# A change to a kernel

A Trainium2 kernel in raw Bass. Each change is traced through the code before it is run; then its result is given, and at the end why.

## The inputs

From the reference program:

~~~python
D_MODEL = 1024
BATCH = 1
SEQ = 256
DEPTH = 2
DEC_BATCH = 8
DEC_SEQ = 1
PAST_LEN = 2048
PAGE_SIZE = 128
HEAD_DIM = 64
N_HEADS = D_MODEL // HEAD_DIM
ATTN_WIDTH = N_HEADS * HEAD_DIM
ATTN_SCALE = HEAD_DIM ** -0.5
D_FF = 4 * D_MODEL
RMS_EPS = 1e-6
REL_BUCKETS = 32
REL_MAX_DIST = 2048
DIL_PATTERNS = ((128, 1), (512, 4), (2048, 16))
N_DIL = len(DIL_PATTERNS)
A_Q_BLOCK = 64
A_IN_COLS = N_DIL * 3 * ATTN_WIDTH
NSA_KV_HEADS = 4
NSA_GROUP = N_HEADS // NSA_KV_HEADS
CMP_LEN = 32
CMP_STRIDE = 16
CMP_HIDDEN = 2 * HEAD_DIM
SEL_BLOCK = 64
SEL_TOPK = 16
SEL_FORCE = 1e4
SLIDE_WIN = 512
B_Q_BLOCK = 32
N_KV_BRANCH = 6
N_PAGED = 4
B_IN_COLS = ATTN_WIDTH + N_KV_BRANCH * NSA_KV_HEADS * HEAD_DIM + 3 * N_HEADS
N_LAYERS_A = (DEPTH + 1) // 2
N_LAYERS_B = DEPTH // 2
kernel_name = 'hybrid_dilated_nsa_decoder_step'
_drawn_inputs = setup_inputs
def setup_inputs(seed: int = 0) -> dict:
    key = jax.random.key(seed)
    ks = jax.random.split(key, 24)
    n_pages = PAST_LEN // PAGE_SIZE
    n_used = DEC_BATCH * n_pages
    n_pool = n_used + max(1, n_used // 4)
    def nrm(k, shape, s):
        return jax.random.normal(k, shape, jnp.float32) * s
    inp = {}
    inp['x_prompt'] = nrm(ks[0], (BATCH, SEQ, D_MODEL), 1.0)
    inp['x_sample'] = nrm(ks[1], (DEC_BATCH, DEC_SEQ, D_MODEL), 1.0)
    for g, (window, _) in enumerate(DIL_PATTERNS):
        inp[f'cache_a_win{g}'] = nrm(ks[2 + g], (N_LAYERS_A, DEC_BATCH, min(window, PAST_LEN), 2, N_HEADS, HEAD_DIM), 1.0)
    inp['cache_b_kv'] = nrm(ks[5], (N_LAYERS_B, n_pool, PAGE_SIZE, N_PAGED, NSA_KV_HEADS, HEAD_DIM), 1.0)
    inp['cache_b_win'] = nrm(ks[6], (N_LAYERS_B, DEC_BATCH, min(SLIDE_WIN, PAST_LEN), 2, NSA_KV_HEADS, HEAD_DIM), 1.0)
    inp['page_table'] = jax.random.permutation(ks[7], n_pool)[:n_used].reshape(DEC_BATCH, n_pages).astype(jnp.int32)
    inp['rel_bias'] = nrm(ks[8], (REL_BUCKETS, N_HEADS), 0.5)
    inp['norm_mix'] = 1.0 + nrm(ks[9], (DEPTH, D_MODEL), 0.05)
    inp['norm_mlp'] = 1.0 + nrm(ks[10], (DEPTH, D_MODEL), 0.05)
    inp['norm_final'] = 1.0 + nrm(ks[11], (D_MODEL,), 0.05)
    inp['a_w_in'] = nrm(ks[12], (N_LAYERS_A, D_MODEL, A_IN_COLS), D_MODEL ** -0.5)
    inp['a_w_out'] = nrm(ks[13], (N_LAYERS_A, ATTN_WIDTH, D_MODEL), ATTN_WIDTH ** -0.5)
    inp['b_w_in'] = nrm(ks[14], (N_LAYERS_B, D_MODEL, B_IN_COLS), D_MODEL ** -0.5)
    inp['b_w_out'] = nrm(ks[15], (N_LAYERS_B, ATTN_WIDTH, D_MODEL), ATTN_WIDTH ** -0.5)
    inp['b_phi_pe'] = nrm(ks[16], (N_LAYERS_B, 2, CMP_LEN, HEAD_DIM), 0.5)
    inp['b_phi_w1'] = nrm(ks[17], (N_LAYERS_B, 2, CMP_LEN * HEAD_DIM, CMP_HIDDEN), (CMP_LEN * HEAD_DIM) ** -0.5)
    inp['b_phi_w2'] = nrm(ks[18], (N_LAYERS_B, 2, CMP_HIDDEN, HEAD_DIM), (CMP_HIDDEN / 2) ** -0.5)
    inp['mlp_w_up'] = nrm(ks[19], (DEPTH, D_MODEL, D_FF), D_MODEL ** -0.5)
    inp['mlp_w_down'] = nrm(ks[20], (DEPTH, D_FF, D_MODEL), D_FF ** -0.5)
    return inp
def setup_inputs(seed=0):
    import zlib
    import numpy as np
    out = dict(_drawn_inputs(seed))
    spreads = {}
    factors = {}
    for name, (base, spread) in spreads.items():
        noise = np.random.default_rng([zlib.crc32(name.encode()), seed]).standard_normal(out[name].shape)
        drawn = base * np.exp(spread * noise) if base else spread * noise
        out[name] = jnp.asarray(drawn.astype(out[name].dtype))
    for name, factor in factors.items():
        out[name] = (out[name] * factor).astype(out[name].dtype)
    return out
~~~

## The kernel

This version passes the check below. Parts that the changes do not touch are left out, as marked.

~~~python
from contextlib import ExitStack
import concourse.bass as bass
import numpy as np
from concourse import mybir
F32 = mybir.dt.float32
I32 = mybir.dt.int32
ALU = mybir.AluOpType
ACT = mybir.ActivationFunctionType
AX = mybir.AxisListType
P = 128
D = 1024
DC = D // P
SEQ = 256
RT = SEQ // P
NB = 8
R = SEQ + NB
H = 16
HD = 64
FF = 4 * D
FC = FF // P
SCALE = HD ** -0.5
# ... lines 22 to 25 left out
NG = 3
KVH = 4
GW = KVH * HD
CMP = 15
CMPS = 127
# ... lines 31 to 43 left out
NS = 2
NJ = NB // NS
C_CMP, C_WIN, C_WNEW, C_SEL, C_SNEW, NLB = 0, 127, 639, 640, 2688, 2689
OHQ = 673
CB_G, CB_IMP, CB_HM, CB_NEW, CB_48, CB_3, CB_HA, NCB = 0, 128, 161, 165, 181, 213, 216, 232
# ... lines 49 to 74 left out
    cb = np.zeros((P, NCB), np.float32)
# ... lines 76 to 102 left out
def program(nc, t):
    with ExitStack() as ctx:
        def sb(name, shape, dt=F32):
            return ctx.enter_context(nc.sbuf_tensor(name, shape, dt))
        S = {n: ctx.enter_context(nc.semaphore(n)) for n in SEMS}
# ... lines 108 to 113 left out
        bk = [ctx.enter_context(nc.psum_tensor(f"bank{i}", [P, 512], F32)) for i in range(8)]
        xT = sb("xT", [P, DC, R])
        hT = sb("hT", [P, DC, R])
        oT = sb("oT", [P, DC, R])
# ... lines 118 to 120 left out
        ident = sb("ident", [P, P])
        ones = sb("ones", [P, P])
        bias = sb("bias", [P, H, 2 * P])
        bias_s = sb("bias_s", [P, NSL, H])
        bias_c = sb("bias_c", [P, RT, H, CMP])
# ... lines 126 to 128 left out
        cb = sb("cb", [P, NCB])
# ... lines 130 to 139 left out
        def at(n, off=None, parts=P):
            o = top[0] if off is None else off
            if off is None:
                top[0] += n
            assert o + n <= AREA, (o + n)
            return area[0:parts, o:o + n]
        qT = at(NG * DC * R).rearrange("p (g c r) -> p g c r", g=NG, c=DC)
        kT = at(NG * DC * R).rearrange("p (g c r) -> p g c r", g=NG, c=DC)
# ... lines 148 to 151 left out
        ob_a = at(NS * HD).rearrange("p (t d) -> p t d", t=NS)
        mixes = (cring[:, 0, 2048:2816], cring[:, 0, 3072:3840])
# ... lines 154 to 163 left out
        hT_f = hT.rearrange("p c r -> p (c r)")
        LG = (turned_f[:, 1536:1920], turned_f[:, 0:768], small[:, 128:512], turned_f[:, 768:1536])
        PT = hT_f[:, 0:2 * 768].rearrange("p (i n) -> p i n", i=2)
        diag_a = hT_f[:, 1536:1536 + 2 * P].rearrange("p (i n) -> p i n", i=2)
        smp = cring[:, 0, 0:2 * D].rearrange("p (t h d) -> p t h d", t=NS, h=H)
# ... lines 169 to 176 left out
        qT2 = at(DC * R).rearrange("p (c r) -> p c r", c=DC)
        kvrow = at(RT * 6 * GW).rearrange("p (t n) -> p t n", t=RT)
        kD = at(2 * KVH * SEQ).rearrange("p (k g t) -> p k g t", k=2, g=KVH)
# ... lines 180 to 186 left out
        kcP = at(60)
        vcP = at(GW)
        kTn = at(2 * 2 * NB).rearrange("p (k g b) -> p k g b", k=2, g=2)
        grow = at(RT * 48).rearrange("p (t h k) -> p t h k", t=RT, k=3)
        qz = at(2 * NB * 32).rearrange("p (g b h) -> p g b h", g=2, b=NB)
        w1_off = top[0]
        w1 = at(2 * 2 * 8 * P).rearrange("p (k i s n) -> p k i s n", k=2, i=2, s=8)
        wab = at(2 * 8 * P).rearrange("p (k s n) -> p k s n", k=2, s=8)
        kslot = (cring.rearrange("p i n -> p (i n)"), at(16 * 2 * GW, 0))
        top[0] = w1_off
        LSB = at(NS * NLB).rearrange("p (t n) -> p t n", t=NS)
        kvtmp = oT_f[:, 0:2 * R].rearrange("p (i r) -> p i r", i=2)
        g48 = oT_f[0:48, 0:NS * P].rearrange("p (t j h) -> p t j h", t=NS, j=NJ)
        gT = oT_f[:, 2 * R:3 * R]
        hid = oT_f[:, 0:2 * 508].rearrange("p (k n) -> p k n", k=2)
        blocks = [x.rearrange("p (f r g n) -> p f r g n", f=2, r=2, g=KVH) for x in (turned_f[:, 0:1024], oT_f[:, 1024:2048])]
        steps = [[x.rearrange("p (f g n) -> p f g n", f=2, g=KVH) for x in y] for y in
                 ((turned_f[:, 1024:1536], turned_f[:, 1536:2048]), (at(512, 16 * 2 * GW), at(512, kc_off)))]
        sums = small.rearrange("p (e g n) -> p e g n", e=2, g=KVH)
        PB = hT_f[:, 0:2 * 640].rearrange("p (i n) -> p i n", i=2)
        diag_b = hT_f[:, 1280:1280 + 6 * P].rearrange("p (i k n) -> p i k n", i=2, k=3)
        XTp = turned_f[:, 0:1024].rearrange("p (k s g n) -> p k s g n", k=2, s=8, g=KVH)
        LB = (turned_f[:, 0:272], turned_f[:, 544:1072], turned_f[:, 272:544], turned_f[:, 1072:1600])
        pe_row = small[0:32, 384:512]
        hidp = small[:, 128:128 + 2 * 60].rearrange("p (k n) -> p k n", k=2)
        ohs = mprompt.rearrange("p m k -> p (m k)")[:, 0:OHQ]
        turned_b = bias.rearrange("p h k -> p (h k)").rearrange("p (i n) -> p i n", i=NTB)
        prodx = at(2 * 2 * NB * 32, 0).rearrange("p (k g b h) -> p k g b h", k=2, g=2, b=NB)
        PTS = at(NS * 21 * P, 0).rearrange("p (t s n) -> p t s n", t=NS, s=21)
        aux = [NS * 21 * P]
        def aux_at(n, parts=P):
            aux[0] += n
            assert aux[0] <= DC * R + RT * 6 * GW + 2 * KVH * SEQ
# ... lines 220 to 232 left out
        mx2 = small[:, 0:12]
        sm2 = small[:, 12:24]
        rc2 = small[:, 24:36]
# ... lines 236 to 299 left out
        E_X, E_AIN, E_AOUT, E_UP0, E_DN0 = 0, 8, 80, 88, 120
        E_BIN, E_BOUT, E_UP1, E_DN1, E_ALL = 128, 149, 157, 189, 197
# ... lines 302 to 405 left out
        def _(pool):
# ... lines 407 to 458 left out
            U0 = 2 * H
            for u in range(2 * H):
# ... lines 461 to 463 left out
                for k in range(3):
                    ins = nc.gpsimd.tensor_scalar(diag_b[:, u % 2, k, :], ident[:, :], rc2[:, 3 * (u % 4) + k:3 * (u % 4) + k + 1], None, ALU.mult)
# ... lines 466 to 469 left out
        def _(pe):
# ... lines 471 to 501 left out
            def rows(r, src, prompt=True):
                b = bk[2 + r % 2]
                if r >= 2:
                    pe.wait_ge(S["rows_evac"], r - 1)
                for rt in range(RT if prompt else 0):
                    pe.transpose(b[:, rt * P:(rt + 1) * P], src[:, rt * P:(rt + 1) * P], ident[:, :])
                pe.transpose(b[0:NB, SEQ:SEQ + P], src[:, SEQ:R], ident[:, :]).then_inc(S["rows_turned"], 1)
            def tile(blk, half, e, rhs, width=P, bank=None):
                pe.wait_ge(S["gemm_evac"], e - 1)
                for c in range(DC):
                    mm = pe.matmul(bk[half if bank is None else bank][0:width, 0:R], wring[:, blk % NW, c, half * P:half * P + width], rhs[:, c, :],
                                   start=(c == 0), stop=(c == DC - 1))
                return mm
            pe.wait_ge(S["h_ready"], DC)
            pe.wait_ge(S["bias_evac"], 8)
            pe.wait_ge(S["gains_ready"], 1)
            def spread_q(n):
                g, b = n // NB, n % NB
                pe.wait_ge(S["oneh_ready"], 3)
                pe.wait_ge(S["rows_evac"], DC * (g + 1))
# ... lines 522 to 527 left out
            def values_a(q):
                st, x, g = q // 6, q // 3 % 2, q % 3
                a_arrived(pe, NK + q)
                for j in range(NJ):
# ... lines 532 to 542 stand in the diff
                    rows(s - 1, *held)
                kind, g, c = s // 24, s // 8 % 3, s % 8
                held = ((qT[:, g, c, :], kT[:, g, c, :], vtmp[:, s % 2, :])[kind], kind > 0)
                if 10 <= s < 10 + NG * NB:
                    spread_q(s - 10)
                if s == 53:
                    pe.wait_ge(S["smax_in"], 1)
                    pe.transpose(bk[7][:, 0:P], mxa, ident[:, :]).then_inc(S["smax_turned"], 1)
# ... lines 551 to 555 left out
                    pe.matmul(bk[7][:, 2 * P:3 * P], ones[:, :], mxa, start=True, stop=True).then_inc(S["smax_den"], 1)
                if s >= 61:
                    pe.wait_ge(S["pa_ready"], 1)
                    values_a(s - 61)
# ... lines 560 to 575 stand in the diff
                pe.wait_ge(S["probs_ready"], u[0] + 1)
                pe.wait_ge(S["diag_ready"], u[0] + 1)
                at_ = 0
# ... lines 579 to 582 left out
                mm.then_inc(S["probs_turned"], 1)
            def pv_a(u):
                h, qt = u // 2, u % 2
                pe.wait_ge(S["pt_ready"], u + 1)
                if u >= 2:
                    pe.wait_ge(S["o_evac"], u - 1)
                n, e = qt + 1, h % 2
                for j in range(NG * n):
# ... lines 591 to 598 stand in the diff
            for i in range(2 * NS):
                st, x = i // 2, i % 2
                for j in range(NJ):
# ... lines 602 to 604 left out
            for u in range(2 * H):
                if u + 2 < 2 * H:
                    score_a(u + 2)
                n = NG * (u % 2 + 1)
                if u == 1:
                    pe.wait_ge(S["oa_copied"], 1)
# ... lines 611 to 613 left out
            pe.wait_ge(S["oa_mixed"], NS)
# ... lines 615 to 629 left out
            def product(blk0, n_blk, e0, rhs, n):
                for j in range(n_blk):
                    blk = blk0 + j
                    pe.wait_ge(w_landed[blk % NW], 16 * (blk // NW + 1))
                    for half in range(2):
                        tile(blk, half, e0 + 2 * j + half, rhs).then_inc(S["gemm_done"], 1)
# ... lines 636 to 639 left out
            def mlp(layer, blk_up, e_up, blk_dn, e_dn):
                pe.wait_ge(S["h_ready"], DC * (2 * layer + 2))
                with pe.Fori(0, 4) as it:
                    for j in range(4):
                        blk = blk_up + j
# ... lines 645 to 652 left out
                with pe.Fori(0, 4) as nb:
                    for kg in range(4):
                        blk = blk_dn + kg
# ... lines 656 to 696 left out
            pe.transpose(bk[6][:, 0:32], pe_row, ident[0:32, 0:32]).then_inc(S["pe_turned"], 1)
# ... lines 698 to 727 left out
                for f in range(2):
                    mm = pe.matmul(accs[2][:, 0:252], w1[:, k, 1, v + 4 * f, :], d2[:, f, :, 0:63], start=(v + f == 0), stop=(v + f == 4))
                mm.then_inc(S["cg_used"], 1)
# ... lines 731 to 742 stand in the diff
                    held = p if p < 12 else None
                    if p == 13:
                        for k in range(2):
                            for i in range(16):
                                mm = pe.matmul(bk[4 + k][:, 0:60], w1[:, k, i // 8, i % 8, :], XTp[:, k, i % 8, :, i // 8:i // 8 + CMP],
                                               start=(i == 0), stop=(i == 15))
                        mm.then_inc(S["hidp_done"], 1)
                    if p == 16:
                        pe.wait_ge(S["gate_ready"], 1)
                        pe.wait_ge(S["rows_evac"], 84)
# ... lines 753 to 757 left out
                        for g in range(KVH):
                            mm = pe.matmul(bk[7][0:CMP, g * HD:(g + 1) * HD], hidp[:, 1, g * CMP:(g + 1) * CMP], w2[:, 1, :], start=True, stop=True)
                        mm.then_inc(S["kcp_done"], 1)
                    if p == 18:
                        pe.wait_ge(S["gate_diag"], 1)
                        for st in range(NS):
                            mm = pe.matmul(bk[3][:, 3 * st:3 * st + 3], g48[:, st].rearrange("p j h -> p (j h)"), cb[0:48, CB_3:CB_3 + 3],
                                           start=True, stop=True)
                        mm.then_inc(S["gateb_done"], 1)
# ... lines 767 to 785 stand in the diff
                pe.wait_ge(S["pt_ready"], U0 + u + 1)
                if u >= 2:
                    pe.wait_ge(S["o_evac"], U0 + u - 1)
                e = h % 2
                o, pt = bk[6 + u % 2][64 * e:64 * e + 64, 0:P], PB[:, u % 2, :]
                pe.matmul(o, vcP[0:CMP, g * HD:(g + 1) * HD], pt[0:CMP, 0:P], start=True, stop=False)
                for k in range(2):
                    for j in range(n):
# ... lines 794 to 801 stand in the diff
                n = u % 2 + 1
                turn_probs((U0 + u, u), [CMP] + [P] * (2 * n), LB[u % 4], [diag_b[:, u % 2, 0, :]] + [diag_b[:, u % 2, 1, :]] * n + [diag_b[:, u % 2, 2, :]] * n)
                if u:
                    pv_b(u - 1)
            pv_b(2 * H - 1)
            pe.wait_ge(S["o_evac"], 4 * H)
# ... lines 808 to 879 left out
            for st in range(NS):
# ... lines 881 to 893 left out
                for it in v_order[5 * st:5 * st + 5]:
                    arrived(pe, it)
                    src = slot_of(it)
                    for s in range(4):
                        for j in range(NJ):
                            blk = 16 + s if it[0] == "wv" else 4 * it[2] + s
# ... lines 900 to 914 left out
        def _(dve):
            own = [0]
            def link(ins):
                own[0] += 1
                ins.then_inc(S["dve_own"], 1)
                dve.wait_ge(S["dve_own"], own[0])
            for c in range(DC):
                dve.wait_ge(S["gemm_done"], c + 1)
                dve.tensor_copy(xT[:, c, :], bk[c % 2][:, 0:R]).then_inc(S["gemm_evac"], 1)
# ... lines 924 to 946 left out
            for i in range(8):
                dve.wait_ge(S["bias_done"], i + 1)
                dve.tensor_copy(bias[:, :, 32 * i:32 * i + 32], bk[3 + i % 2].rearrange("p (k h) -> p h k", h=H)).then_inc(S["bias_evac"], 1)
# ... lines 950 to 956 left out
            dve.tensor_tensor(nbias[:, :, :], bias_s[:, SL_NEW, :].unsqueeze(1).broadcast_to([P, NB, H]),
                              mnew[:, :].unsqueeze(2).broadcast_to([P, NB, H]), ALU.add).then_inc(S["bias_evac"], 1)
            dve.wait_ge(S["bias_done"], 10)
            for rt in range(RT):
                ins = dve.tensor_tensor(bias_c[:, rt, :, :], bk[6][:, rt * CMP * H:(rt + 1) * CMP * H].rearrange("p (n h) -> p h n", h=H),
                                        mcmp[:, rt, :].unsqueeze(1).broadcast_to([P, H, CMP]), ALU.add)
            ins.then_inc(S["bias_evac"], 1)
            def dots(n):
# ... lines 965 to 972 left out
                dve.tensor_reduce(LA[:, b, g, :], scr.rearrange("p (h d) -> p h d", h=H), AX.X, ALU.add).then_inc(S["qa_read"], 1)
            def logits_new():
                scr = scrs[0]
                dve.wait_ge(S["rows_evac"], 48)
                dve.wait_ge(S["qa_read"], NG * NB)
                link(dve.tensor_tensor(scr, rowq, rowk, ALU.mult))
                link(dve.tensor_reduce(newdot, scr.rearrange("p (h d) -> p h d", h=H), AX.X, ALU.add))
                dve.scalar_tensor_tensor(LA[:, :, 3, :], newdot.unsqueeze(1).broadcast_to([P, NB, H]), SCALE, nbias[:, :, :], ALU.mult, ALU.add)\
                   .then_inc(S["newdot_read"], 1)
                old = LA[:, :, 0:3, :].rearrange("p b s h -> p b (s h)")
                dve.scalar_tensor_tensor(old, old, SCALE, bias_s[:, 0:3, :].rearrange("p s h -> p (s h)").unsqueeze(1).broadcast_to([P, NB, 3 * H]),
# ... lines 984 to 992 stand in the diff
                    dve.wait_ge(S["rows_turned"], s - 1)
                dve.tensor_tensor((qT[:, g, c, :], kT[:, g, c, :], vtmp[:, s % 2, :])[kind], src, y_r, ALU.mult).then_inc(S["gemm_evac"], 1)
                if 2 <= s < 2 + NG:
                    i = 32 * (s - 2)
                    dve.tensor_copy(oneh[i:i + NB], ident[i:i + NB, i:i + NB].unsqueeze(2).broadcast_to([NB, NB, P])).then_inc(S["oneh_ready"], 1)
                if 11 <= s < 11 + NG * NB:
# ... lines 999 to 1001 left out
                if s == 54:
                    dve.wait_ge(S["smax_turned"], 1)
                    link(dve.tensor_reduce(m1, bk[7][:, 0:P], AX.X, ALU.max))
                    dve.tensor_scalar(diag, ident[:, :], m1, None, ALU.mult).then_inc(S["smax_diag"], 1)
                if s == 56:
                    dve.wait_ge(S["smax_bc"], 1)
                    mb = bk[7][:, P:2 * P].rearrange("p (b h) -> p b h", h=H).unsqueeze(2).broadcast_to(per_bh)
                    dve.tensor_tensor(LA, LA, mb, ALU.subtract).then_inc(S["smax_sub"], 1)
                if s == 58:
                    dve.wait_ge(S["smax_exp"], 1)
                    dve.tensor_reduce(mxa, LA.rearrange("p b s h -> p b h s"), AX.X, ALU.add).then_inc(S["smax_sum"], 1)
                if s == 60:
# ... lines 1014 to 1054 stand in the diff
                    evac_o(0, u - 3)
                if u in (5, 9):
                    mix_a(u // 8)
            diag_of(2 * H - 1)
            evac_o(0, 2 * H - 3)
            evac_o(0, 2 * H - 2)
# ... lines 1061 to 1072 left out
            def add_tiles(blk0, n):
                for i in range(DC):
                    dve.wait_ge(S["gemm_done"], done_at(blk0) + i + 1)
                    dve.tensor_tensor(xT[:, i, :], bk[i % 2][:, 0:R], xT[:, i, :], ALU.add).then_inc(S["gemm_evac"], 1)
# ... lines 1077 to 1079 left out
            def mlp(blk_up, e_up, blk_dn, n):
                with dve.Fori(0, 4) as it:
                    for j in range(8):
# ... lines 1083 to 1085 left out
                        dve.wait_ge(S["gemm_done"], done)
                        dve.scalar_tensor_tensor(up_all[:, bass.ds(col, R)], bk[j % 2][:, 0:R], 0.0, y_r, ALU.max, ALU.mult).then_inc(S["gemm_evac"], 1)
                        dve.wait_ge(S["gemm_evac"], evac)
# ... lines 1089 to 1092 left out
                    dve.tensor_tensor(xT[:, i, :], bk[i % 2][:, 0:R], xT[:, i, :], ALU.add).then_inc(S["gemm_evac"], 1)
# ... lines 1094 to 1103 left out
            def taps(m):
# ... lines 1105 to 1108 left out
                ins = dve.tensor_tensor(d2[:, :, :, 0:63], x[:, :, 0, :, 1:64], x[:, :, 1, :, 0:63], ALU.subtract)
                ins.then_inc(S["cg_steps"], 1)
            def hidden_sums(i):
# ... lines 1112 to 1122 left out
                dve.tensor_tensor(sums[:, 1, :, 0:63], a1[:, :, 0:63], sums[:, 1, :, 0:63], ALU.add).then_inc(S["sums_ready"], 1)
# ... lines 1124 to 1131 left out
            for m in range(NCG * NB):
# ... lines 1133 to 1143 left out
                if m % 4 == 0 and m:
                    hidden_sums(m // 4 - 1)
                if m % 4 == 2 and m >= 4:
# ... lines 1147 to 1155 stand in the diff
                    if i >= 2:
                        dve.wait_ge(S["rows_turned"], 72 + i - 1)
                    kind = i // 2
                    if kind in (2, 4):
                        dve.tensor_tensor(kTn[:, kind // 2 - 1, i % 2, :], src[:, SEQ:R], y_r[:, SEQ:R], ALU.mult)
                    for y in range(2 if kind in (0, 1, 2, 4) else 0):
                        for x in range(2):
                            g, half = 2 * (i % 2) + x, src[64 * x:64 * x + 64, 0:SEQ]
# ... lines 1164 to 1169 left out
                    ins = dve.tensor_tensor(kvtmp[:, i % 2, :], src, y_r, ALU.mult)
                else:
                    ins = dve.tensor_tensor(gT[0:48], bk[0][0:48, 0:R], y_r[0:48], ALU.mult)
                ins.then_inc(S["gemm_evac"], 1)
                if i == 15:
                    dve.wait_ge(S["gate_ready"], 1)
                    dve.wait_ge(S["rows_turned"], 84)
                    for st in range(NS):
                        ins = dve.tensor_tensor(g48[:, st], cb[0:48, CB_48:CB_48 + 32].unsqueeze(1).broadcast_to([48, NJ, 32]),
                                                gT[0:48, SEQ + NJ * st:SEQ + NJ * (st + 1)].unsqueeze(2).broadcast_to([48, NJ, 32]), ALU.mult)
                    ins.then_inc(S["gate_diag"], 1)
                if i == 17:
                    dve.wait_ge(S["gate_turned"], 1)
                    dve.tensor_copy(grow.rearrange("p t h k -> p t (h k)"), bk[2][:, 0:96].rearrange("p (t n) -> p t n", t=RT)).then_inc(S["gates_ready"], 1)
# ... lines 1184 to 1186 left out
                    dve.tensor_copy(vcP[0:CMP, :], bk[7][0:CMP, 0:GW]).then_inc(S["kcp_ready"], 1)
                if i == 19:
                    dve.wait_ge(S["gateb_done"], 1)
                    dve.tensor_copy(gS.rearrange("p t k -> p (t k)"), bk[3][:, 0:6]).then_inc(S["gates_ready"], 1)
            def build_qz():
                link(dve.memset(qz.rearrange("p g b h -> p (g b h)"), 0.0))
                for e in range(2):
                    q = qT2[64 * e:64 * e + 64, :, SEQ:R].rearrange("p c b -> p b c")
                    for x in range(2):
                        for gp in range(2):
# ... lines 1197 to 1231 stand in the diff
                    build_qz()
            rc_of(2 * H - 1)
            for u in range(2 * H - 3, 2 * H):
                evac_o(U0, u)
            dve.wait_ge(S["pv_done"], 4 * H)
            dve.wait_ge(S["qb_ready"], 1)
            for k in range(2):
                for gp in range(2):
                    ins = dve.tensor_tensor(prodx[:, k, gp], qz[:, gp], kTn[:, k, gp].unsqueeze(2).broadcast_to([P, NB, 32]), ALU.mult)
            ins.then_inc(S["prod_ready"], 1)
# ... lines 1242 to 1249 left out
            def chain_new():
                dve.wait_ge(S["newb_done"], 1)
                for st in range(NS):
                    for k, c in ((0, C_SNEW), (1, C_WNEW)):
                        dve.scalar_tensor_tensor(LSB[:, st, c:c + 1], bk[6][:, 256 + 2 * st + k:257 + 2 * st + k], SCALE, LSB[:, 1, c:c + 1], ALU.mult, ALU.add)
                    ins = dve.scalar_tensor_tensor(LSB[:, st, 0:CMPS], bk[6][:, st * CMPS:(st + 1) * CMPS], SCALE, LSB[:, 1, 0:CMPS], ALU.mult, ALU.add)
                link(ins)
                for st in range(NS):
                    dve.tensor_reduce(mxb[:, st, 0:1], LSB[:, st, 0:CMPS], AX.X, ALU.max, negate=True).then_inc(S["maxb_ready"], 1)
            def chain_pc():
                dve.wait_ge(S["expb_done"], NS)
                link(dve.reciprocal(rcb[:, :, 0], smb[:, :, 0]))
                for st in range(NS):
                    ins = dve.tensor_scalar(pcn[:, st, :], LSB[:, st, 0:CMPS], rcb[:, st, 0:1], None, ALU.mult)
                ins.then_inc(S["pcn_ready"], 1)
# ... lines 1265 to 1289 left out
            def weigh_s(st):
# ... lines 1291 to 1294 left out
                for k, c, n in ((0, C_CMP, CMPS), (1, C_SEL, 2049), (2, C_WIN, 513)):
                    ins = dve.tensor_scalar(LSB[:, st, c:c + n], LSB[:, st, c:c + n], rcb[:, st, k:k + 1], None, ALU.mult)
                link(ins)
                for k, c in ((0, C_SNEW), (1, C_WNEW)):
                    ins = dve.tensor_scalar(pnx[:, st, k, :], cb[:, CB_NEW + NB * st:CB_NEW + NB * (st + 1)], LSB[:, st, c:c + 1], None, ALU.mult)
# ... lines 1300 to 1333 left out
            def mix_s(st):
# ... lines 1335 to 1337 left out
                dve.tensor_reduce(ob[:, st, :], omix.rearrange("p g d -> p d g"), AX.X, ALU.add).then_inc(S["ob_mixed"], 1)
# ... lines 1339 to 1351 left out
            for c in range(DC):
                dve.scalar_tensor_tensor(hT[:, c, :], xT[:, c, :], gains[:, 32 + c:33 + c], y_r, ALU.mult, ALU.mult).then_inc(S["h_ready"], 1)
        @block.scalar
        def _(act):
            def squares_of(n):
                for c in range(DC):
                    act.wait_ge(S["gemm_evac"], (E_AIN, E_UP0, E_BIN, E_UP1, E_ALL)[n] - DC + c + 1)
                    if c == 7:
                        act.wait_ge(S["sumsq_done"], DC * n + 1)
                    nc.scalar.activation(sq7[:, c % 7, :], xT[:, c, :], ACT.Square).then_inc(S["sq_ready"], 1)
            def norm(n):
                act.wait_ge(S["var_ready"], n + 1)
# ... lines 1364 to 1375 stand in the diff
                    act.wait_ge(S["newdot_read"], 1)
                act.wait_ge(S["rows_turned"], s + 1)
                b = bk[2 + s % 2]
# ... lines 1379 to 1382 left out
                nc.scalar.copy(new[:, c * P:(c + 1) * P], b[0:NB, SEQ:SEQ + P]).then_inc(S["rows_evac"], 1)
                if kind and c == DC - 1:
                    act.wait_ge(S["rows_evac"], s + 1)
# ... lines 1386 to 1392 left out
            for i in range(2 * NS):
                ins = nc.scalar.copy(smp_f[:, 512 * i:512 * i + 512], bk[4 + i][:, :])
            ins.then_inc(S["oa_copied"], 1)
            def copy_pt(u, parts_cols, PTb):
                act.wait_ge(S["probs_turned"], u + 1)
                if u >= 2:
                    act.wait_ge(S["pv_done"], u - 1)
                for parts, bank, c0, n, o in parts_cols:
                    ins = nc.scalar.copy(PTb[0:parts, o:o + n], bk[bank][0:parts, c0:c0 + n])
                ins.then_inc(S["pt_ready"], 1)
# ... lines 1403 to 1412 stand in the diff
            def square(n):
                act.wait_ge(S["sq_turned"], n + 1)
                if n >= NTB:
# ... lines 1416 to 1419 left out
            act.wait_ge(S["pv_done"], 2 * H)
# ... lines 1421 to 1425 left out
            def hidden(i):
# ... lines 1427 to 1432 left out
                nc.scalar.activation(h[:, :, 1:127:2], sums[:, 1, :, 0:63], ACT.Relu, bias=peb[:, k:k + 1]).then_inc(S["hid_ready"], 1)
            for m in range(NCG * NB):
                for h in range(2):
# ... lines 1436 to 1439 left out
                    ins = nc.scalar.copy(*regroup(m, h, 1, 0))
                    if h == 0:
                        nc.scalar.copy(*regroup(m, h, 0, 1))
                        ins = nc.scalar.copy(*regroup(m, h, 1, 1))
                    ins.then_inc(S["cg_copy_a"], 1)
# ... lines 1445 to 1467 left out
            U0 = 2 * H
            def pt_b(u):
# ... lines 1470 to 1474 left out
                for np_, bank, c0, n, o in parts:
                    ins = nc.scalar.copy(PB[0:np_, u % 2, o:o + n], bk[bank][0:np_, c0:c0 + n])
                ins.then_inc(S["pt_ready"], 1)
            for u in range(2 * H):
                act.wait_ge(S["max_ready"], U0 + u + 1)
                n = (u % 2 + 1) * P
                L, o = LB[u % 4], 3 * (u % 4)
                for k, (a, w) in enumerate(((0, CMP), (16, n), (16 + n, n))):
                    ins = nc.scalar.activation(L[:, a:a + w], L[:, a:a + w], ACT.Exp, bias=mx2[:, o + k:o + k + 1], accum_out=sm2[:, o + k:o + k + 1])
# ... lines 1484 to 1552 left out
~~~

## The check

Each version is built for the chip and then run in the instruction-level simulator with its race detector on. The run must end, and the outputs must be finite and agree with the reference within bounds. A version can fail by a data race, a semaphore race, a deadlock, NaN or inf, wrong values, a read of memory that it has not written, or a refusal by the build. The simulator fills memory that was never written with NaN and refuses most reads of bytes that still belong to an earlier tile.

## Change 1, to the kernel above

~~~diff
--- before.py
+++ after.py
@@ -532,11 +532,24 @@
                     mm = pe.matmul(bk[4 + 2 * st + x][32 * j:32 * j + H, :], LA[:, NJ * st + j, g, :], a_slot(NK + q)[:, 512 * j:512 * j + 512],
                                    start=(g == 0), stop=False)
                 mm.then_inc(S["pva_done"], 1)
+            def score_a(u):
+                h, qt = u // 2, u % 2
+                q0, c = HD * (h % 2), h // 2
+                if u >= 2:
+                    pe.wait_ge(S["logits_read"], u - 1)
+                n = (qt + 1) * P
+                for g in range(NG):
+                    out = bk[0][:, g * P:(g + 1) * P] if qt == 0 else (bk[1][:, g * 256:(g + 1) * 256] if g < 2 else bk[2][:, 0:256])
+                    mm = pe.matmul(out, qT[q0:q0 + HD, g, c, qt * P:(qt + 1) * P], kT[q0:q0 + HD, g, c, 0:n], start=True, stop=True)
+                mm.then_inc(S["scores_done"], 1)
             held = None
             for s in range(72):
                 blk, half = s // 2, s % 2
                 if half == 0:
                     pe.wait_ge(w_landed[blk % NW], 16 * (blk // NW + 1))
+                if s == 71:
+                    pe.wait_ge(S["gemm_evac"], E_AIN + 71)
+                    score_a(0)
                 tile(blk, half, E_AIN + s, hT).then_inc(S["gemm_done"], 1)
                 if held is not None:
                     pe.wait_ge(S["gemm_evac"], E_AIN + s)
@@ -560,16 +573,6 @@
             values_a(11)
             pe.wait_ge(S["gemm_evac"], E_AOUT)
             rows(71, *held)
-            def score_a(u):
-                h, qt = u // 2, u % 2
-                q0, c = HD * (h % 2), h // 2
-                if u >= 2:
-                    pe.wait_ge(S["logits_read"], u - 1)
-                n = (qt + 1) * P
-                for g in range(NG):
-                    out = bk[0][:, g * P:(g + 1) * P] if qt == 0 else (bk[1][:, g * 256:(g + 1) * 256] if g < 2 else bk[2][:, 0:256])
-                    mm = pe.matmul(out, qT[q0:q0 + HD, g, c, qt * P:(qt + 1) * P], kT[q0:q0 + HD, g, c, 0:n], start=True, stop=True)
-                mm.then_inc(S["scores_done"], 1)
             def turn_probs(u, widths, src, diags):
                 if u[1] >= 2:
                     pe.wait_ge(S["pt_ready"], u[0] - 1)
@@ -591,8 +594,6 @@
                     mm = pe.matmul(bk[6 + u % 2][64 * e:64 * e + 64, 0:P], V[:, j % n, j // n, h * HD:(h + 1) * HD], PT[:, u % 2, j * P:(j + 1) * P],
                                    start=(j == 0), stop=(j == NG * n - 1))
                 mm.then_inc(S["pv_done"], 1)
-            pe.wait_ge(S["bias_evac"], 10)
-            score_a(0)
             pe.wait_ge(S["rows_evac"], 71)
             score_a(1)
             pe.wait_ge(S["rows_evac"], 72)
@@ -731,12 +732,31 @@
             compressed(2 * NB - 1)
             pe.wait_ge(S["comp_read"], 2 * NB)
             pe.wait_ge(S["h_ready"], 3 * DC)
+            U0 = 2 * H
+            def score_b(u):
+                h, qt = u // 2, u % 2
+                q0, c, g, n = HD * (h % 2), h // 2, h // KVH, (qt + 1) * P
+                if u >= 2:
+                    pe.wait_ge(S["logits_read"], U0 + u - 1)
+                q = qT2[q0:q0 + HD, c, qt * P:(qt + 1) * P]
+                b, o = (bk[0], 16) if qt == 0 else (bk[1], 0)
+                pe.matmul((bk[0] if qt == 0 else bk[2])[:, 0:CMP], q, kcP[q0:q0 + HD, g * CMP:(g + 1) * CMP], start=True, stop=True)
+                for k in range(2):
+                    mm = pe.matmul(b[:, o + k * n:o + (k + 1) * n], q, kD[q0:q0 + HD, k, g, 0:n], start=True, stop=True)
+                mm.then_inc(S["scores_done"], 1)
             held, p = None, 0
             for j in range(11):
                 blk = B_BIN + j
                 pe.wait_ge(w_landed[blk % NW], 16 * (blk // NW + 1))
                 for half in range(2 if j != 6 else 1):
-                    tile(blk, half, E_BIN + p, hT, P if j != 6 else 48, p % 2).then_inc(S["gemm_done"], 1 if j != 6 else 2)
+                    if p == 19:
+                        pe.wait_ge(S["kcp_ready"], 1)
+                    if p == 20:
+                        pe.wait_ge(S["gates_ready"], 1)
+                        pe.wait_ge(S["gemm_evac"], E_BIN + 19)
+                        score_b(0)
+                        score_b(1)
+                    tile(blk, half, E_BIN + p, hT, P if j != 6 else 48, p % 2 if p < 19 else 26 - p).then_inc(S["gemm_done"], 1 if j != 6 else 2)
                     if held is not None:
                         pe.wait_ge(S["gemm_evac"], E_BIN + held + 1)
                         rows(72 + held, kvtmp[:, held % 2, :])
@@ -767,19 +787,6 @@
                     p += 1
             pe.wait_ge(S["gemm_evac"], E_BOUT)
             pe.wait_ge(S["gates_ready"], 2)
-            pe.wait_ge(S["kcp_ready"], 1)
-            U0 = 2 * H
-            def score_b(u):
-                h, qt = u // 2, u % 2
-                q0, c, g, n = HD * (h % 2), h // 2, h // KVH, (qt + 1) * P
-                if u >= 2:
-                    pe.wait_ge(S["logits_read"], U0 + u - 1)
-                q = qT2[q0:q0 + HD, c, qt * P:(qt + 1) * P]
-                b, o = (bk[0], 16) if qt == 0 else (bk[1], 0)
-                pe.matmul((bk[0] if qt == 0 else bk[2])[:, 0:CMP], q, kcP[q0:q0 + HD, g * CMP:(g + 1) * CMP], start=True, stop=True)
-                for k in range(2):
-                    mm = pe.matmul(b[:, o + k * n:o + (k + 1) * n], q, kD[q0:q0 + HD, k, g, 0:n], start=True, stop=True)
-                mm.then_inc(S["scores_done"], 1)
             def pv_b(u):
                 h, qt = u // 2, u % 2
                 g, n = h // KVH, qt + 1
@@ -794,8 +801,6 @@
                         mm = pe.matmul(o, kvrow[:, j, (3 + 2 * k) * GW + g * HD:(3 + 2 * k) * GW + (g + 1) * HD],
                                        pt[:, (1 + k * n + j) * P:(2 + k * n + j) * P], start=False, stop=(k == 1 and j == n - 1))
                 mm.then_inc(S["pv_done"], 1)
-            score_b(0)
-            score_b(1)
             for u in range(2 * H):
                 if u + 2 < 2 * H:
                     score_b(u + 2)
@@ -984,9 +989,46 @@
                                          ALU.mult, ALU.add).then_inc(S["newdot_read"], 1)
                 dve.wait_ge(S["newdot_read"], 2)
                 dve.tensor_reduce(mxa, LA.rearrange("p b s h -> p b h s"), AX.X, ALU.max).then_inc(S["smax_in"], 1)
+            def evac_o(first, u):
+                h, qt = u // 2, u % 2
+                e = h % 2
+                dve.wait_ge(S["pv_done"], first + u + 1)
+                dve.tensor_copy(oT[64 * e:64 * e + 64, h // 2, qt * P:(qt + 1) * P], bk[6 + u % 2][64 * e:64 * e + 64, 0:P]).then_inc(S["o_evac"], 1)
+            def diag_of(u):
+                dve.wait_ge(S["probs_ready"], u + 1)
+                if u >= 2:
+                    dve.wait_ge(S["probs_turned"], u - 1)
+                link(dve.reciprocal(rc2[:, u % 4:u % 4 + 1], sm2[:, u % 4:u % 4 + 1]))
+                dve.scalar_tensor_tensor(diag_a[:, u % 2, :], ident[:, :], rc2[:, u % 4:u % 4 + 1], ident[:, :], ALU.mult, ALU.mult).then_inc(S["diag_ready"], 1)
+            def mix_a(st):
+                dve.wait_ge(S["oa_copied"], 1)
+                link(dve.tensor_tensor(smp[:, st], smp[:, st], cb[:, CB_HA:CB_HA + H].unsqueeze(2).broadcast_to([P, H, HD]), ALU.mult))
+                dve.tensor_reduce(ob_a[:, st, :], smp[:, st].rearrange("p h d -> p d h"), AX.X, ALU.add).then_inc(S["oa_mixed"], 1)
+            def logits_a(u):
+                h, qt = u // 2, u % 2
+                dve.wait_ge(S["scores_done"], u + 1)
+                dve.wait_ge(S["mix_ready"], h + 1)
+                if u >= 4:
+                    dve.wait_ge(S["probs_turned"], u - 3)
+                L, mix = LG[u % 4], mixes[h % 2]
+                bm = mix.rearrange("p (g k) -> p g k", g=NG)
+                if qt == 0:
+                    ins = dve.scalar_tensor_tensor(L[:, 0:384].rearrange("p (g k) -> p g k", g=NG), bk[0][:, 0:384].rearrange("p (g k) -> p g k", g=NG),
+                                                   SCALE, bm[:, :, P:2 * P], ALU.mult, ALU.add)
+                else:
+                    dve.scalar_tensor_tensor(L[:, 0:512], bk[1][:, :], SCALE, mix[:, 0:512], ALU.mult, ALU.add)
+                    ins = dve.scalar_tensor_tensor(L[:, 512:768], bk[2][:, 0:256], SCALE, mix[:, 512:768], ALU.mult, ALU.add)
+                ins.then_inc(S["logits_read"], 1)
+            def max_a(u):
+                dve.wait_ge(S["logits_read"], u + 1)
+                dve.tensor_reduce(mx2[:, u % 4:u % 4 + 1], LG[u % 4][:, 0:384 * (u % 2 + 1)], AX.X, ALU.max, negate=True).then_inc(S["max_ready"], 1)
             per_bh = [P, NB, 4, H]
             for s in range(72):
                 kind, g, c = s // 24, s // 8 % 3, s % 8
+                if s == 71:
+                    dve.wait_ge(S["rows_evac"], 49)
+                    logits_a(0)
+                    max_a(0)
                 dve.wait_ge(S["gemm_done"], done_at(0) + s + 1)
                 src = bk[s % 2][:, 0:R]
                 if kind == 2 and s >= 50:
@@ -1014,41 +1056,11 @@
                     dve.wait_ge(S["smax_den"], 1)
                     link(dve.reciprocal(rs, bk[7][:, 2 * P:3 * P]))
                     dve.tensor_tensor(LA, LA, rs.rearrange("p (b h) -> p b h", h=H).unsqueeze(2).broadcast_to(per_bh), ALU.mult).then_inc(S["pa_ready"], 1)
-            def evac_o(first, u):
-                h, qt = u // 2, u % 2
-                e = h % 2
-                dve.wait_ge(S["pv_done"], first + u + 1)
-                dve.tensor_copy(oT[64 * e:64 * e + 64, h // 2, qt * P:(qt + 1) * P], bk[6 + u % 2][64 * e:64 * e + 64, 0:P]).then_inc(S["o_evac"], 1)
-            def diag_of(u):
-                dve.wait_ge(S["probs_ready"], u + 1)
-                if u >= 2:
-                    dve.wait_ge(S["probs_turned"], u - 1)
-                link(dve.reciprocal(rc2[:, u % 4:u % 4 + 1], sm2[:, u % 4:u % 4 + 1]))
-                dve.scalar_tensor_tensor(diag_a[:, u % 2, :], ident[:, :], rc2[:, u % 4:u % 4 + 1], ident[:, :], ALU.mult, ALU.mult).then_inc(S["diag_ready"], 1)
-            def mix_a(st):
-                dve.wait_ge(S["oa_copied"], 1)
-                link(dve.tensor_tensor(smp[:, st], smp[:, st], cb[:, CB_HA:CB_HA + H].unsqueeze(2).broadcast_to([P, H, HD]), ALU.mult))
-                dve.tensor_reduce(ob_a[:, st, :], smp[:, st].rearrange("p h d -> p d h"), AX.X, ALU.add).then_inc(S["oa_mixed"], 1)
-            dve.wait_ge(S["rows_evac"], 49)
             for u in range(2 * H):
-                h, qt = u // 2, u % 2
-                dve.wait_ge(S["scores_done"], u + 1)
-                dve.wait_ge(S["mix_ready"], h + 1)
-                if u >= 4:
-                    dve.wait_ge(S["probs_turned"], u - 3)
-                L, mix = LG[u % 4], mixes[h % 2]
-                bm = mix.rearrange("p (g k) -> p g k", g=NG)
-                if qt == 0:
-                    ins = dve.scalar_tensor_tensor(L[:, 0:384].rearrange("p (g k) -> p g k", g=NG), bk[0][:, 0:384].rearrange("p (g k) -> p g k", g=NG),
-                                                   SCALE, bm[:, :, P:2 * P], ALU.mult, ALU.add)
-                else:
-                    dve.scalar_tensor_tensor(L[:, 0:512], bk[1][:, :], SCALE, mix[:, 0:512], ALU.mult, ALU.add)
-                    ins = dve.scalar_tensor_tensor(L[:, 512:768], bk[2][:, 0:256], SCALE, mix[:, 512:768], ALU.mult, ALU.add)
-                ins.then_inc(S["logits_read"], 1)
                 if u:
+                    logits_a(u)
                     diag_of(u - 1)
-                dve.wait_ge(S["logits_read"], u + 1)
-                dve.tensor_reduce(mx2[:, u % 4:u % 4 + 1], L[:, 0:384 * (qt + 1)], AX.X, ALU.max, negate=True).then_inc(S["max_ready"], 1)
+                    max_a(u)
                 if u == 3:
                     dve.wait_ge(S["rows_stored"], 16 * 12)
                 if u >= 3:
@@ -1147,9 +1159,43 @@
                     compressed(m // 4 - 1)
             hidden_sums(2 * NB - 1)
             compressed(2 * NB - 1)
+            U0 = 2 * H
+            def rc_of(u):
+                h, qt = u // 2, u % 2
+                dve.wait_ge(S["probs_ready"], U0 + u + 1)
+                sm, rc = sm2[:, 3 * (u % 4):3 * (u % 4) + 3], rc2[:, 3 * (u % 4):3 * (u % 4) + 3]
+                link(dve.tensor_scalar(rc, sm, 1e-30, None, ALU.max))
+                link(dve.reciprocal(rc, rc))
+                dve.tensor_tensor(rc, rc, grow[:, qt, h, :], ALU.mult).then_inc(S["rc_ready"], 1)
+            def logits_b(u):
+                h, qt = u // 2, u % 2
+                n = (qt + 1) * P
+                dve.wait_ge(S["scores_done"], U0 + u + 1)
+                if u >= 4:
+                    dve.wait_ge(S["probs_turned"], U0 + u - 3)
+                L = LB[u % 4]
+                dve.scalar_tensor_tensor(L[:, 0:CMP], (bk[0] if qt == 0 else bk[2])[:, 0:CMP], SCALE, bias_c[:, qt, h, :], ALU.mult, ALU.add)
+                b, o = (bk[0], 16) if qt == 0 else (bk[1], 0)
+                bm = bias[:, h, 256 - n:256].unsqueeze(1).broadcast_to([P, 2, n])
+                L2 = L[:, 16:16 + 2 * n].rearrange("p (k n) -> p k n", k=2)
+                dve.scalar_tensor_tensor(L2, b[:, o:o + 2 * n].rearrange("p (k n) -> p k n", k=2), SCALE, bm, ALU.mult, ALU.add).then_inc(S["logits_read"], 1)
+            def max_b(u):
+                n = (u % 2 + 1) * P
+                L = LB[u % 4]
+                L2 = L[:, 16:16 + 2 * n].rearrange("p (k n) -> p k n", k=2)
+                dve.wait_ge(S["logits_read"], U0 + u + 1)
+                mx = mx2[:, 3 * (u % 4):3 * (u % 4) + 3]
+                dve.tensor_reduce(mx[:, 0:1], L[:, 0:CMP], AX.X, ALU.max, negate=True)
+                link(dve.tensor_reduce(mx[:, 1:3], L2, AX.X, ALU.max, negate=True))
+                dve.tensor_scalar(mx[:, 0:1], mx[:, 0:1], 1e29, None, ALU.min).then_inc(S["max_ready"], 1)
             for i in range(21):
+                if i == 20:
+                    dve.wait_ge(S["mix_ready"], H + 1)
+                    logits_b(0)
+                    max_b(0)
+                    rc_of(0)
                 dve.wait_ge(S["gemm_done"], done_at(B_BIN) + i + 1 + (i >= 12))
-                src = bk[i % 2][:, 0:R]
+                src = bk[i % 2 if i < 19 else 26 - i][:, 0:R]
                 if i > 12:
                     ins = dve.tensor_tensor(qT2[:, i - 13, :], src, y_r, ALU.mult)
                 elif i < 12:
@@ -1197,35 +1243,12 @@
                             c = 4 * gp + 2 * x
                             ins = dve.tensor_copy(qz[64 * x:64 * x + 64, gp, :, 0:H].rearrange("p b (c e) -> p b c e", e=2)[:, :, c:c + 2, e], q[:, :, c:c + 2])
                 ins.then_inc(S["qb_ready"], 1)
-            U0 = 2 * H
-            def rc_of(u):
-                h, qt = u // 2, u % 2
-                dve.wait_ge(S["probs_ready"], U0 + u + 1)
-                sm, rc = sm2[:, 3 * (u % 4):3 * (u % 4) + 3], rc2[:, 3 * (u % 4):3 * (u % 4) + 3]
-                link(dve.tensor_scalar(rc, sm, 1e-30, None, ALU.max))
-                link(dve.reciprocal(rc, rc))
-                dve.tensor_tensor(rc, rc, grow[:, qt, h, :], ALU.mult).then_inc(S["rc_ready"], 1)
-            dve.wait_ge(S["gemm_evac"], E_BOUT)
-            dve.wait_ge(S["mix_ready"], H + 1)
             for u in range(2 * H):
-                h, qt = u // 2, u % 2
-                n = (qt + 1) * P
-                dve.wait_ge(S["scores_done"], U0 + u + 1)
-                if u >= 4:
-                    dve.wait_ge(S["probs_turned"], U0 + u - 3)
-                L = LB[u % 4]
-                dve.scalar_tensor_tensor(L[:, 0:CMP], (bk[0] if qt == 0 else bk[2])[:, 0:CMP], SCALE, bias_c[:, qt, h, :], ALU.mult, ALU.add)
-                b, o = (bk[0], 16) if qt == 0 else (bk[1], 0)
-                bm = bias[:, h, 256 - n:256].unsqueeze(1).broadcast_to([P, 2, n])
-                L2 = L[:, 16:16 + 2 * n].rearrange("p (k n) -> p k n", k=2)
-                dve.scalar_tensor_tensor(L2, b[:, o:o + 2 * n].rearrange("p (k n) -> p k n", k=2), SCALE, bm, ALU.mult, ALU.add).then_inc(S["logits_read"], 1)
                 if u:
-                    rc_of(u - 1)
-                dve.wait_ge(S["logits_read"], U0 + u + 1)
-                mx = mx2[:, 3 * (u % 4):3 * (u % 4) + 3]
-                dve.tensor_reduce(mx[:, 0:1], L[:, 0:CMP], AX.X, ALU.max, negate=True)
-                link(dve.tensor_reduce(mx[:, 1:3], L2, AX.X, ALU.max, negate=True))
-                dve.tensor_scalar(mx[:, 0:1], mx[:, 0:1], 1e29, None, ALU.min).then_inc(S["max_ready"], 1)
+                    logits_b(u)
+                    if u > 1:
+                        rc_of(u - 1)
+                    max_b(u)
                 if u >= 3:
                     evac_o(U0, u - 3)
                 if u == 4:
@@ -1364,12 +1387,19 @@
                 nc.scalar.activation(rv[:, 1, :], rv[:, 0, :], ACT.Sqrt).then_inc(S["std_ready"], 1)
             squares_of(0)
             norm(0)
+            def exp_a(u):
+                act.wait_ge(S["max_ready"], u + 1)
+                n = 384 * (u % 2 + 1)
+                L = LG[u % 4][:, 0:n]
+                nc.scalar.activation(L, L, ACT.Exp, bias=mx2[:, u % 4:u % 4 + 1], accum_out=sm2[:, u % 4:u % 4 + 1]).then_inc(S["probs_ready"], 1)
             act.wait_ge(S["rows_zero"], 3)
             for s in range(72):
                 kind, g, c = s // 24, s // 8 % 3, s % 8
                 if s == 57:
                     act.wait_ge(S["smax_sub"], 1)
                     nc.scalar.activation(LA, LA, ACT.Exp).then_inc(S["smax_exp"], 1)
+                if s == 71:
+                    exp_a(0)
                 if s > 24 and c == 0:
                     act.wait_ge(S["rows_stored"], 32 * (s // 8 - 3))
                 if s == 56:
@@ -1403,10 +1433,8 @@
             def pt_a(u):
                 copy_pt(u, [(P, 3, 0, 384, 0)] if u % 2 == 0 else [(P, 4, 0, 512, 0), (P, 5, 0, 256, 512)], PT[:, u % 2, :])
             for u in range(2 * H):
-                act.wait_ge(S["max_ready"], u + 1)
-                n = 384 * (u % 2 + 1)
-                L = LG[u % 4][:, 0:n]
-                nc.scalar.activation(L, L, ACT.Exp, bias=mx2[:, u % 4:u % 4 + 1], accum_out=sm2[:, u % 4:u % 4 + 1]).then_inc(S["probs_ready"], 1)
+                if u:
+                    exp_a(u)
                 if u:
                     pt_a(u - 1)
             pt_a(2 * H - 1)
~~~

### Trace

1. Hunks in order.
- PE, `score_a` moved up. At `s == 71` PE waits `gemm_evac >= E_AIN + 71` and runs `score_a(0)` on bk[0] before tile 71.
- PE, `bias_evac >= 10` and the later `score_a(0)` removed.
- PE, `score_b` moved up. `kcp_ready` is waited at p 19. At p 20 come `gates_ready >= 1`, `gemm_evac >= E_BIN+19`, `score_b(0)` and `score_b(1)` (bk[0], bk[1], bk[2]). Tiles 19 and 20 go to banks 7 and 6.
- PE, the old `kcp_ready` wait and the two late scores removed.
- DVE, helpers moved. At `s == 71` come `rows_evac >= 49`, `logits_a(0)`, `max_a(0)` (LG[0], mx2).
- DVE, the A loop calls the helpers for u >= 1.
- DVE, B helpers moved. At `i == 20` come `mix_ready >= H+1`, `logits_b(0)`, `max_b(0)`, `rc_of(0)`. The evacuation reads `26 - i`.
- DVE, the B loop drops `gemm_evac >= E_BOUT`; `rc_of(u-1)` runs only for u > 1.
- ACT, `exp_a(0)` at `s == 71`.

2. Is bk[0] free for `score_a(0)`? Tiles use `s % 2`, so tile 70 was the last in bk[0]. E_AIN+71 = 79 evacuations mean s = 0..70 are copied out. Tile 71 goes to bk[1]. `score_a(0)` reads qT at c=0 (s = 0, 8, 16) and kT at c=0 (s = 24, 32, 40), all evacuated. `logits_read` is not needed for u < 2. `score_a(1)` writes bk[1] and bk[2] after `gemm_evac >= E_AOUT` (80), so tile 71 has been read. The banks hold.

3. Can phase A lock up? DVE at s=71 waits `scores_done >= 1`, which PE raises before tile 71 and without needing evacuation 71. DVE also waits `mix_ready >= 1` from Pool, whose lines 407 to 458 are left out. If Pool waits for the last value matmuls, PE still gets there: tile 71 needs 78 evacuations, `rows(70)` needs `rows_evac >= 69`, then `values_a(10)` and `values_a(11)` run before PE waits for 80. ACT finishes row 70 before `exp_a(0)`, which needs only `max_ready >= 1`. No cycle appears in printed lines.

4. Does removing `bias_evac >= 10` expose bk[6]? Its reader is the DVE `bias_c` pair, placed before every s-loop evacuation. `values_a` for st=1 writes bk[6] and bk[7] behind `pa_ready`, a later DVE increment; DVE is strict FIFO and its linked instructions follow. `bias_c` itself has only DVE readers in what is printed. That order does not rest on the removed wait.

5. LG[0] is `turned_f[:, 1536:1920]`, now written before `values_a(11)` reads LA and before `rows(71)` reads vtmp. The homes of LA and vtmp are left out, so an overlap cannot be decided. The old pre-loop guard, `rows_evac >= 49`, is kept in front.

6. hT in phase A: tile 71 reads all of hT. `diag_a` and PT lie in hT_f. `diag_of(0)` still runs in the u=1 trip, after DVE waited for `gemm_done` of tile 71; PT copies wait for `probs_turned`, later on PE. Only LG and mx2 are written early, neither in hT. This closes, and it shows which question to put to phase B.

7. Banks in phase B. p=19 goes to 26-19 = 7: bk[7] last held the vcP product, read before `kcp_ready`, waited at p 19. p=20 goes to bank 6, matching DVE's `26 - i`. bk[6] is next used by `pv_b(0)`, behind `gemm_evac >= E_BOUT`. For the scores, E_BIN+19 = 147 covers i = 0..18, so tile 18 (bk[0]) and tile 17 (bk[1]) are read. bk[2] held the gates, read at i=17 before `gates_ready` reaches 1. `score_b(0)` takes columns 0:15 and 16:272 of bk[0]; `score_b(1)` takes all 512 of bk[1] and 15 of bk[2]. All fit.

8. Operands of those scores: qT2 c=0 comes from i=13, kD from i < 12, kcP precedes `kcp_ready`. DVE at i=20 waits `scores_done >= U0+1`, issued before tile 20, so DVE and PE do not block each other. `grow` for `rc_of(0)` was copied at i=17 on the same DVE queue, with linked instructions between. ACT's lines 1445 to 1467 are unseen; its printed u=0 trip needs only `max_ready >= U0+1`.

9. Who acts on `rc_ready`? Pool's u=0 trip writes `diag_b[:, u % 2, k, :]` from `ident` and `rc2`. `diag_b = hT_f[:, 1280:1280 + 6 * P]`; for u=0 this is columns 1280 to 1663. hT is [P, 8, 264], so chunk 4 is 1056..1319, chunk 5 is 1320..1583, chunk 6 is 1584..1847. Pool overwrites parts of chunks 4, 5 and 6.

10. Who still reads them? Tile 20: `tile(blk, half, E_BIN + p, hT, ...)` with `rhs[:, c, :]`, c = 0..7. It is issued after `score_b(1)`. The chain to Pool's write is: `score_b(0)` raises scores_done, `logits_b(0)`, `max_b(0)`, ACT Exp, `rc_of(0)` raises rc_ready, Pool writes. No link waits for `gemm_done` of tile 20: DVE's wait for it stands below `rc_of(0)` in the i=20 body. PE may also be held at `w_landed` only at half 0 (p=19), which does not help order tile 20's completion.

11. Was it ordered before? Yes. Old DVE waited `gemm_evac >= E_BOUT`, all 21 tiles evacuated, before any logit, so every `rc_ready` implied that hT had been read. That wait is gone and `rc_of(0)` stands ahead of evacuation 20. Lines 461 to 463 on Pool are left out; the old order needed nothing there about hT. `probs_turned` for reuse would apply only from u=2 on, and the diff has no Pool hunk.

12. Could `mix_ready >= H+1` or PE's later waits supply the order? `mix_ready` is raised by Pool itself, ahead of its diagonals, and says nothing of tile 20. PE waits for `diag_ready` after tile 20, which orders Pool before PE's readers, not tile 20 before Pool. Later diagonals (u=1) follow `rc_of(1)`, past DVE's wait for tile 20, so only u=0 is exposed.

13. Weighing. Banks, counts and progress hold in printed lines. The one fault found is Pool's write of `diag_b[:, 0]` into hT against tile 20's reads of chunks 4 to 6. In time the matmuls may usually finish first, but nothing printed orders them, and a race detector judges order. The forecast is a data race in SBUF, short of certainty because Pool's wait lines and the homes of LA and vtmp are unseen.

Verdict before the run: it fails with a data race (chance of passing: 24 in 100).

### Result

The version failed with a data race.

~~~text
RaceCondition: Single-core race (core 0)
WRITE(hT) without proper synchronization with prior op READ(hT) which is PE instruction #3168, but this WRITE is only synchronized with PE instructions through #3160.
Prior Instruction I-10628 :  PE Matmult out=[dt.float32@bank6_set:[[512, 128], [1, 264]]] in=[dt.float32@hT_set+1056:[[2112, 128], [1, 264]], dt.float32@wring_set+5248:[[8192, 128], [1, 128]]] start_tensor_calc=False stop_tensor_calc=False tile_size=(128, 128) tile_position=(0, 0) 
Current Instruction I-4625 :  PL TensorScalarPtr wait:S[rc_ready]>=1 out=[dt.float32@hT_set+1280:[[2112, 128], [1, 128]]] in=[dt.float32@ident_set:[[128, 128], [1, 128]], dt.float32@small_set+24:[[512, 128], [1, 1]]] op0=AluOpType.mult reverse0=False op1=AluOpType.bypass reverse1=False apply_transpose=False is_tensor_scalar_addr=False is_scalar_tensor_tensor=False is_tensor_tensor_scan=False negate_second_output=False 
~~~

## Trying a fix

Steps 9 to 11 found it. Matmul #3168 is tile 20's chunk 4 read, `hT_set+1056` into bank 6; the Pool write at `hT_set+1280` is `diag_b[:, 0, 0]`. Synchronization through #3160 fits `score_b(0)`. The repair puts `rc_of(0)` behind tile 20's `gemm_done`.

~~~diff
--- before.py
+++ after.py
@@ -1194,6 +1194,7 @@
                     logits_b(0)
                     max_b(0)
+                dve.wait_ge(S["gemm_done"], done_at(B_BIN) + i + 1 + (i >= 12))
+                if i == 20:
                     rc_of(0)
-                dve.wait_ge(S["gemm_done"], done_at(B_BIN) + i + 1 + (i >= 12))
                 src = bk[i % 2 if i < 19 else 26 - i][:, 0:R]
                 if i > 12:
~~~

`rc_ready` now follows DVE's wait for the last matmul of tile 20, so Pool's first diagonals follow every hT read. PE issues tile 20 without needing `rc_ready`, and ACT needs only `max_ready`, so no cycle appears in printed lines. No count or space changes. The remaining risk is a fault after the reported write: the bank 6 evacuation, later probability turns, or left-out Pool and ACT waits. The printed orders for these hold, which favours a pass. Chance of passing: 86 in 100.

The patched version passed the check.

The run confirms that the order was missing: with `rc_of(0)` behind DVE's wait for tile 20, the check passes, in the simulator and not on a chip. The patch cures the fault and adds little order. It gives up the overlap of `rc_of(0)` and Pool's first diagonals with tile 20; the early scores, logits, maximum and Exp stay. By the printed lines, restoring `if u:` before `rc_of(u - 1)` and dropping the early call would also put it behind that wait; this was not run.

## Why change 1 failed

The rule comes from the code and the message: a write into hT needs a chain from the last matmul that reads the overwritten columns, whatever name the buffer carries. In the kernel before the change DVE waited for `gemm_evac >= E_BOUT` ahead of every layer-B logit.

The Trainium skill's architecture overview calls unsynchronised access to the same memory by two engines a real hazard.

The trace in hindsight. Steps 9 and 10 decided it: the columns of `diag_b` laid over hT's chunks, and the absence of any wait for tile 20 before `rc_ready`. Step 11 names the removed `E_BOUT` wait. Step 6 is false in a detail: it says that only LG and mx2 are written early, but `exp_a(0)` at `s == 71` also writes `sm2` through `accum_out`. `sm2` lies in `small`, not in hT, so the step's conclusion stands.

Step 3 rested on Pool's left-out lines, step 5 on the unseen homes of LA and vtmp, step 8 on ACT's unseen lines, and step 11 on Pool's unseen waits. The message closes the last: the reported write carries the wait for `rc_ready`, and no wait before it on Pool orders it behind PE past #3160. The patched version keeps the other moves and passes, so for the simulator it settles the doubts of steps 3, 5 and 8.

To carry over. When the first unit of a phase is moved ahead of the last tile of the previous product, follow its semaphore chain to every engine, and check each buffer written at the end of it for aliases of that tile's operands.
